# A change to a kernel

A Trainium2 kernel in raw Bass. Each change is traced through the code before it is run; then its result is given, and at the end why.

## The inputs

From the reference program:

~~~python
D_MODEL = 1024
BATCH = 1
SEQ = 256
DEPTH = 1
GRID_W = 64
CTX_LEN = 256
N_HEADS = 6
QK_NOPE_DIM = 128
QK_ROPE_DIM = 64
V_HEAD_DIM = 128
Q_LORA_RANK = 384
KV_LORA_RANK = 256
MLA_WIDTH = N_HEADS * V_HEAD_DIM
FOURIER_GROUPS = 4
FOURIER_GROUP_DIM = 64
FOURIER_WIDTH = FOURIER_GROUPS * FOURIER_GROUP_DIM
MIX_WIDTH = MLA_WIDTH + FOURIER_WIDTH
IN_PROJ_WIDTH = FOURIER_WIDTH + Q_LORA_RANK + KV_LORA_RANK + QK_ROPE_DIM
ROPE_BASE = 10000.0
Q_BLOCK = 128
N_EXPERTS = 32
TOP_K = 4
D_FF = 1024
SWIGLU_LIMIT = 7.0
SWIGLU_ALPHA = 1.702
EXPERT_BLOCK = 128
RMS_EPS = 1e-6
N_MOD = 6
D_A = D_MODEL // 2
GMLP_GROUPS = 4
GMLP_CHUNK = 128
D_B = D_MODEL // 2
CONV_WIDTH = 31
HEAD_DIM = 64
N_HEADS_2 = D_MODEL // 128
D_C = N_HEADS_2 * HEAD_DIM
MOBA_BLOCK = 256
MOBA_TOPK = 3
Q_CHUNK = 128
N_BRANCH = 3
D_BRANCH = 512
W_IN_COLS = 3 * D_A + 3 * D_B + 4 * D_C + N_BRANCH * D_MODEL
ALPHA = (2 * DEPTH) ** 0.25
BETA = (8 * DEPTH) ** -0.25
LN_EPS = 1e-5
DEPTH_3 = 2
N_MOD_3 = 9
def setup_inputs(seed=0):
    out = dict(first_inputs(seed))
    for name, value in second_inputs(seed + 1).items():
        if name != "x":
            out[name + "_2"] = value
    for name, value in third_inputs(seed + 2).items():
        if name != "x":
            out[name + "_3"] = value
    return out
def setup_inputs(seed=0):
    import zlib
    import numpy as np
    out = dict(_drawn_inputs(seed))
    spreads = {}
    factors = {'norm_ffn_post': 2.742,
     'norm_q_lat': 6.343,
     'b_gate': 8.0,
     'b_up': 8.0,
     'b_down': 8.0,
     'mod_b_3': 5.453,
     'norm_g_3': 3.539,
     'pool_scale_3': 6.277,
     'diff_lambda_3': 8.0,
     'diff_subln_g_3': 7.573}
    for name, (base, spread) in spreads.items():
        noise = np.random.default_rng([zlib.crc32(name.encode()), seed]).standard_normal(out[name].shape)
        drawn = base * np.exp(spread * noise) if base else spread * noise
        out[name] = jnp.asarray(drawn.astype(out[name].dtype))
    for name, factor in factors.items():
        out[name] = (out[name] * factor).astype(out[name].dtype)
    return out
~~~

## The kernel

This version passes the check below. Parts that the changes do not touch are left out, as marked.

~~~python
from contextlib import ExitStack, contextmanager
import concourse.bass as bass
import numpy as np
from concourse import mybir
F32 = mybir.dt.float32
F32R = mybir.dt.float32r
I32 = mybir.dt.int32
ALU = mybir.AluOpType
ACT = mybir.ActivationFunctionType
AX = mybir.AxisListType.X
P = 128
D = 1024
SEQ = 256
TT = SEQ // P
KT = D // P
RMS_EPS = 1e-6
LN_EPS = 1e-5
PIECE = 1024
H_MLA, NOPE, ROPE, VDIM = 6, 128, 64, 128
# ... lines 20 to 24 left out
SLOTS = 64
# ... lines 26 to 37 left out
VECTORS = [
    [("norm_attn_pre", 8), ("norm_ffn_pre", 8), ("norm_q_lat", 3), ("norm_kv_lat", 2)],
    [("conv_b_2", 4), ("cv_ln_g_2", 4), ("cv_ln_b_2", 4), ("norm_g_3", 48), ("diff_subln_g_3", 1)],
    [("mod_b_3", 144)], [("conv_w_2", 124)], [("b_gate", 256)], [("b_up", 256)],
]
CONDITIONS = ("c", "c_ctx", "c_3")
class Signal:
    def __init__(self, nc, name, unit=1):
        self.sem, self.unit = nc.alloc_semaphore(name=name), unit
        self.sent, self.seen, self.turn, self.base = 0, {}, 0, 0
    def up(self):
        self.sent += self.unit
        return self.sem, self.unit
    def own(self, back=0):
        return self.sem, self.turn + (self.sent - back * self.unit)
    def next(self, eng, n=1):
        who = eng.engine
        self.seen[who] = self.seen.get(who, self.base) + n * self.unit
        return self.sem, self.turn + self.seen[who]
    def passed(self, eng, n):
        self.next(eng, n)
    def catch_up(self, eng, back=0):
        self.seen[eng.engine] = self.sent - back * self.unit
    def ahead(self, n=1):
        return self.sem, self.base + n * self.unit
# ... lines 63 to 65 left out
        before = [(s.sent, s.seen.get(eng.engine, s.base)) for s, _ in per_turn]
# ... lines 67 to 77 left out
class Core:
    def __init__(self, ctx, nc, ins, out):
        self.nc, self.ins, self.out, self.ctx = nc, ins, out, ctx
        self.bank = [ctx.enter_context(nc.psum_tensor(f"bank{b}", [P, 512], F32)) for b in range(8)]
        self.filled = [Signal(nc, f"filled{b}") for b in range(8)]
        self.emptied = [Signal(nc, f"emptied{b}") for b in range(8)]
        sb = lambda name, shape: ctx.enter_context(nc.sbuf_tensor(name, shape, F32))
        self.stage_signals = []
        self.x = sb("x", [P, TT, D])
        self.hT = sb("hT", [P, KT, SEQ])
        self.ident = sb("ident", [P, P])
        self.ones = sb("ones", [P, P])
        self.vec, n = {}, 0
        for group in VECTORS:
# ... lines 92 to 94 left out
        self.cols = sb("cols", [P, n])
        self.cact = sb("cact", [P, KT])
        self.sq = sb("sq", [P, TT, 2])
        self.spare_column = sb("spare_column", [P, 1])
    def hold(self, name, shape):
        return self.ctx.enter_context(self.nc.sbuf_tensor(name, shape, F32, side="right"))
    def load_root(self, act):
        self.nc.scalar.activation(self.spare_column[:], self.ones[:, 0:1], ACT.Sqrt)
    def warm(self, pe, b, n):
        for _ in range(n):
            self.nc.tensor.matmul(self.bank[b][:, 0:P], self.ones[:], self.ones[:], start=True, stop=True)
# ... lines 106 to 109 left out
    def first_w_in_2(self, sp):
        w_in = self.ins["w_in_2"].rearrange("(k p) n -> p k n", p=P)
# ... lines 112 to 114 left out
    def column(self, name, at=0, n=1):
        a = self.vec[name] + at
        return self.cols[:, a:a + n]
    def claim(self, pe, b):
        if self.filled[b].sent:
            pe.wait_ge(self.emptied[b].sem, self.filled[b].turn + self.filled[b].sent)
    def read(self, eng, b):
        return self.emptied[b].sem, self.filled[b].turn + self.filled[b].seen[eng.engine]
    def copied(self, pe, *banks):
        for b in banks:
            pe.wait_ge(self.emptied[b].sem, self.filled[b].turn + self.filled[b].sent)
class Stage:
    def __init__(self, core, name):
        self.core, self.nc, self.name, self.ctx = core, core.nc, name, ExitStack()
# ... lines 129 to 135 left out
    def sb(self, name, shape, dtype=F32):
        return self.ctx.enter_context(self.nc.sbuf_tensor(f"{self.name}_{name}", shape, dtype))
    def sem(self, name, unit=1):
        signal = Signal(self.nc, f"{self.name}_{name}", unit)
        self.core.stage_signals.append(signal)
        return signal
    def landed(self, name):
# ... lines 143 to 158 stand in the diff
        self.zeroed, self.conditioned = st.sem("pad_zeroed"), st.sem("conditioned")
    def sync_conditions(self, sp):
        for k, name in enumerate(CONDITIONS):
# ... lines 162 to 177 stand in the diff
    def scalar(self, act):
        nc, core = self.nc, self.core
        act.wait_ge(*self.c_in.next(act, len(CONDITIONS)))
        act.wait_ge(*self.zeroed.next(act))
        for k in range(2):
# ... lines 183 to 202 stand in the diff
        for h in range(2):
            o = slice(h * half, (h + 1) * half)
            if first and j == 0 and bias is not None:
                op = vec.scalar_tensor_tensor(dst[:, o], src[:, j, o], c[:, j:j + 1], bias[:, o], ALU.mult, ALU.add)
# ... lines 207 to 215 left out
class SideSums:
    def __init__(self, st, w, first, n_pieces, acc, n_turns, slot=None, bias=None):
        self.st, self.rows, self.acc, self.first = st, KT // 2, acc, first
        self.per_turn = n_pieces // n_turns
        self.n_pieces, self.before, self.n_turns = n_pieces, n_pieces % n_turns, n_turns
# ... lines 221 to 223 left out
        self.w_in = [st.landed(f"side_in{s}") for s in range(2)]
        self.w_used = [st.sem(f"side_used{s}") for s in range(2)]
        self.step = st.sem("side_step")
        self.b_row, self.bias = bias, None
        self.b_in, self.zeroed = st.landed("side_b_in"), st.sem("side_zeroed")
# ... lines 229 to 232 left out
    def gpsimd(self, pool, ready=None):
# ... lines 234 to 268 left out
class Norm:
    def __init__(self, st, x, hT, scale=None, shift=None, tag="", normalise=False, xn=None,
                 squared=False):
        self.st, self.x, self.hT, self.scale, self.shift = st, x, hT, scale, shift
        self.normalise, self.squared = normalise or scale is not None, squared
        self.sum_sq = st.sem(f"sum_sq{tag}")
        self.total, self.root = st.sem(f"total{tag}"), st.sem(f"root{tag}")
        self.normed = st.sem(f"normed{tag}")
        self.inv = st.sem(f"inv{tag}")
        self.hT_dve, self.hT_act = st.sem(f"hT_dve{tag}"), st.sem(f"hT_act{tag}")
        if self.normalise:
            self.xn = st.sb(f"xn{tag}", [P, TT, D]) if xn is None else xn
            self.small = st.sb(f"small{tag}", [P, 4 * TT])
        else:
            self.xn = x
    def scalar(self, act):
        self.scalar_rows(act)
        self.scalar_columns(act)
# ... lines 287 to 297 left out
        nc, core = self.st.nc, self.st.core
# ... lines 299 to 311 left out
    def vector(self, dve):
        self.vector_rows(dve)
        self.vector_columns(dve)
    def vector_rows(self, dve):
        vec = self.st.nc.vector
# ... lines 317 to 332 left out
        nc, core = self.st.nc, self.st.core
# ... lines 334 to 346 left out
    def tensor(self, pe, wait=True):
        nc, core = self.st.nc, self.st.core
# ... lines 349 to 364 left out
class RmsResidual:
    def __init__(self, st, banks, row, y, junk):
        self.st, self.banks, self.row, self.y, self.junk = st, banks, row, y, junk
        self.small = st.sb("post_small", [P, 4, TT])
        self.sq = st.sb("post_sq", [P, TT, 2])
        self.squared, self.total, self.root, self.inv, self.added = [st.sem(f"post_{n}") for n in (
            "squared", "total", "root", "inv", "added")]
# ... lines 372 to 375 left out
    def scalar(self, act):
        core, run = self.st.core, self.st.nc.scalar.activation
        core.load_root(act)
        for t, n, b, o in self.parts():
            act.wait_ge(*core.filled[b].next(act))
            run(self.junk[:, t, o], core.bank[b][:], ACT.Square, accum_out=self.sq[:, t, n:n + 1])\
                .then_inc(*self.squared.up())
            if n:
                act.wait_ge(*self.total.next(act))
                run(self.small[:, 1, t:t + 1], self.small[:, 0, t:t + 1], ACT.Sqrt, scale=1.0 / D)\
                    .then_inc(*self.root.up())
        squares_of_x(core, act, self.added, self.banks)
    def vector(self, dve):
        core, vec, small = self.st.core, self.st.nc.vector, self.small
        for t, n, b, o in self.parts():
# ... lines 391 to 400 left out
            dve.wait_ge(*core.read(dve, b))
            vec.tensor_tensor(core.x[:, t, o], core.x[:, t, o], self.y[:, t, o], ALU.add).then_inc(*self.added.up())
def squares_of_x(core, act, added, banks):
    for t in range(TT):
        for n in range(2):
            act.wait_ge(*added.next(act))
            core.nc.scalar.activation(core.bank[banks[2 * t + n]][:], core.x[:, t, n * 512:(n + 1) * 512], ACT.Square,
                                      accum_out=core.sq[:, t, n:n + 1])
def mla(core):
    nc, ins = core.nc, core.ins
    tab = ins["tables"]
    with Stage(core, "mla") as st:
        win = st.sb("win", [P, KT * D])
        w_in = win[:, 0:KT * W_IN1].rearrange("p (k n) -> p k n", n=W_IN1)
        w_out = win[:, :].rearrange("p (k n) -> p k n", n=D)
        wq = st.sb("wq", [P, QT, H_MLA * (NOPE + ROPE)])
        wkv = st.sb("wkv", [P, KVT, H_MLA * (NOPE + VDIM)])
        wf = st.sb("wf", [P, 2, P])
        tabs = st.sb("tabs", [P, AT["upper"] - AT["cos1"]])
# ... lines 420 to 426 stand in the diff
        brows = st.sb("brows", [P, 512])
        sums = st.sb("sums", [P, 2, 2 * PIECE])
        sums_in = st.landed("sums_in")
        pre = {name: core.column(name, 0, KT) for name in ("norm_attn_pre", "norm_ffn_pre")}
        def load_chunk(sp, c):
            pair, j = c // KT, c % KT
            sp.dma_start(wm[c % RING][:], ins["w_mod"].rearrange("(p j) n -> p j n", j=KT)
                         [:, j, pair * 2 * PIECE:(pair + 1) * 2 * PIECE]).then_inc(*wm_in[c % RING].up())
        def use_chunk(pe, j):
            b = 4
            pe.wait_ge(*wm_in[j % RING].next(pe))
            if j == 0:
                core.claim(pe, b)
            for g in range(4):
                last = nc.tensor.matmul(core.bank[b][32 * g:32 * g + 32, :], core.cpad[:, j, :],
                                        wm[j % RING][:, g * 512:(g + 1) * 512], start=j == 0, stop=j == KT - 1)
            last.then_inc(*(core.filled[b] if j == KT - 1 else wm_used[j % RING]).up())
# ... lines 444 to 452 left out
        def turn_rows(pe, b):
            for j in range(4):
                last = nc.tensor.transpose(core.bank[b][:, j * P:(j + 1) * P], brows[:, j * P:(j + 1) * P],
                                           core.ident[:])
            last.then_inc(*core.filled[b].up())
        def mod_columns(b, piece, which):
# ... lines 459 to 518 stand in the diff
            def _(dve):
# ... lines 520 to 561 stand in the diff
            wide = TT * (FOUR + Q_RANK + KV_RANK)
            lat = s1.sb("lat", [P, wide + TT * KV_RANK])
            px = lat[:, 0:wide].rearrange("p (t n) -> p t n", t=TT)
            pc = lat[:, wide:].rearrange("p (t n) -> p t n", t=TT)
# ... lines 566 to 573 left out
            mixT = s1.sb("mixT", [P, KT, SEQ])
            kT = [s1.sb(f"kT{i}", [P, 2 * SEQ]) for i in range(2)]
# ... lines 576 to 580 left out
            apost = ctx_hT[:].rearrange("p k n -> p (k n)")[:, 0:D]
            hidden = core.hT[:].rearrange("p k n -> p (k n)").rearrange("p (t d) -> p t d", t=TT)
            post = RmsResidual(s1, (3, 4, 5, 6), apost, hidden, ctx_x)
            w_out_in, gain_in = s1.landed("w_out_in"), s1.landed("gain_in")
# ... lines 585 to 590 stand in the diff
            SC = float(NOPE + ROPE) ** -0.5
            latents = [px[:, t, FOUR:FOUR + Q_RANK] for t in range(TT)] + \
                      [px[:, t, FOUR + Q_RANK:] for t in range(TT)] + [pc[:, t, :] for t in range(TT)]
            BLOCKS = [(i, t) for t in range(TT) for i in range(2)]
            wq_heads = wq[:].rearrange("p k (h c) -> p k h c", c=NOPE + ROPE)
            wm_used_early = [w.sent - w.seen.get(nc.sync.engine, 0) for w in wm_used]
            at = {}
            def fill(last, b, what):
                last.then_inc(*core.filled[b].up())
                at[what] = b, core.filled[b].sent
            def ready(eng, what):
                b, n = at[what]
                eng.wait_ge(core.filled[b].sem, n)
                return core.bank[b]
            def free(what):
                return core.emptied[at[what][0]].up()
            def taken(eng, *whats):
                for what in whats:
                    b, n = at[what]
                    eng.wait_ge(core.emptied[b].sem, n)
# ... lines 611 to 616 stand in the diff
                    wm_used[s].passed(sp, wm_used_early[s])
# ... lines 618 to 645 stand in the diff
                        last = nc.tensor.matmul(bank[7][:, t * 256:(t + 1) * 256], ctx_hT[:, k, t * P:(t + 1) * P],
                                                w_in[:, k, FOUR + Q_RANK:FOUR + Q_RANK + KV_RANK],
                                                start=k == 0, stop=k == KT - 1)
                fill(last, 7, "pc")
                pe.wait_ge(*small_in.next(pe, 7))
# ... lines 651 to 822 left out
            def _(dve):
# ... lines 824 to 827 left out
                def chunks(count):
                    for _ in range(count):
                        add_chunk(dve, next(todo))
                def take_px(t):
                    src = ready(dve, ("px", t, 0))
                    vec.tensor_copy(px[:, t, 0:448], src[:, 0:448]).then_inc(*free(("px", t, 0)))
                def normalise(first, end, sizes):
                    dve.wait_ge(*lat_sq.next(dve, end - first))
                    for a, b, size in sizes:
                        op = vec.tensor_scalar(stat[:, 6 + a:6 + b], stat[:, a:b], 1.0 / size, RMS_EPS, ALU.mult, ALU.add)
                    op.then_inc(*lat_mean.up())
                    dve.wait_ge(*lat_root.next(dve))
                    vec.reciprocal(stat[:, 18 + first:18 + end], stat[:, 12 + first:12 + end]).then_inc(*lat_inv.up())
                    dve.wait_ge(*lat_inv.own())
# ... lines 842 to 851 stand in the diff
                vec.tensor_copy(pc, src[:].rearrange("p (t n) -> p t n", t=TT)).then_inc(*free("pc"))
                for g in range(2):
                    src = ready(dve, ("dft", g))
                    vec.tensor_copy(fa[:, g, :], src[:]).then_inc(*free(("dft", g)))
                normalise(4, 6, ((4, 6, KV_RANK),))
                dve.wait_ge(*small_in.next(dve, 7))
                taken(dve, "kr")
                src = ready(dve, "kr_turned")
                vec.tensor_tensor(rot[:, 1, :], src[:, 0:SEQ], sin, ALU.mult).then_inc(*free("kr_turned"))
# ... lines 861 to 864 left out
                for b, fs in ((2, (0, 1)), (3, (2,))):
# ... lines 866 to 869 left out
                    op.then_inc(*free(("qlT", b)))
# ... lines 871 to 894 left out
                def finish(p):
                    for i, t in BLOCKS:
                        n = (2 * p + i) * TT + t
                        taken(dve, ("scores", p, i, t))
                        vec.reciprocal(soft[:, 3, n:n + 1], soft[:, 2, n:n + 1]).then_inc(*step.up())
                        dve.wait_ge(*step.own())
                        vec.tensor_scalar(prob[i][:, t, :], prob[i][:, t, :], soft[:, 3, n:n + 1], None, ALU.mult)\
                            .then_inc(*normed.up())
                def take_out(p):
                    src = ready(dve, ("out", p))
                    vec.tensor_copy(mixT[:, 2 * p:2 * p + 2, :], src[:].rearrange("p (i n) -> p i n", i=2))\
                        .then_inc(*free(("out", p)))
                chunks(3)
                take_q(0)
                take_v(0)
                rotate(0)
# ... lines 911 to 919 stand in the diff
                rotate(1)
                take_v(3)
                chunks(2)
# ... lines 923 to 934 left out
                vec.scalar_tensor_tensor(core.mod1[:, 5, :], src[:, KT:2 * KT], 1.0, pre["norm_ffn_pre"],
                                         ALU.add, ALU.mult).then_inc(*free("columns"))
# ... lines 937 to 945 left out
            def _(act):
                run = nc.scalar.activation
                def squares(first, end):
                    for i in range(first, end):
                        junk = kT[i % 2][:, 0:latents[i].shape[-1]]
                        if i >= 2:
                            act.wait_ge(*lat_sq.own(1))
                        run(junk, latents[i], ACT.Square, accum_out=stat[:, i:i + 1]).then_inc(*lat_sq.up())
# ... lines 954 to 962 stand in the diff
                for rows in range(2):
                    for half in range(2):
                        op = run(kr[rows * ROPE:(rows + 1) * ROPE, half * SEQ:(half + 1) * SEQ],
# ... lines 966 to 971 stand in the diff
                gain = core.column("norm_kv_lat", 0, KVT)
                for f in range(KVT):
                    src = ready(act, ("kvT", f))
                    run(kvT[:, f, :], src[:], ACT.Identity, scale=gain[:, f:f + 1]).then_inc(*free(("kvT", f)))
                def keys(h):
                    src = ready(act, ("keys", h))
                    run(kT[h % 2][:], src[:], ACT.Copy).then_inc(*free(("keys", h)))
                def take_v(t):
                    src = ready(act, ("v", t, 0))
                    run(v[:, t, 0:3 * VDIM], src[:, 0:3 * VDIM], ACT.Copy).then_inc(*free(("v", t, 0)))
                def exponents(p):
                    for i, t in BLOCKS:
                        n = (2 * p + i) * TT + t
                        act.wait_ge(*top.next(act))
                        run(prob[i][:, t, :], core.bank[at["scores", p, i, t][0]][:], ACT.Exp, bias=soft[:, 1, n:n + 1],
                            scale=SC, accum_out=soft[:, 2, n:n + 1]).then_inc(*free(("scores", p, i, t)))
# ... lines 988 to 1015 left out
class FirstItem:
    def __init__(self, st):
        self.h_rows = st.sb("h_rows", [P, TT, D])
        self.choice = st.sb("choice", [P, TT, SLOTS])
        self.x_rows, self.xs = st.sb("x_rows", [P, 512]), st.sb("xs", [P, KT * SLOTS])
        self.slot_no = st.sb("slot_no", [P, 2 * SLOTS])
        self.bd = st.sb("bd", [E, D])
        self.post = st.sb("post", [P, D])
        self.bias_in, self.post_in = st.landed("bias_in"), st.landed("post_in")
def adjacent(j):
    first = j // ROWS * ROWS * P + j % ROWS
    return slice(first, first + (P - 1) * ROWS + 1, ROWS)
def route(core, item, gatesT, info, first_slot, expert_of, weights_of, n_items, ends_of, weights):
    nc, ins = core.nc, core.ins
    N = ITEMS + 1
    with Stage(core, "route") as st:
# ... lines 1032 to 1034 left out
        w_in, b_in, small_in = st.landed("w_in"), st.landed("b_in"), st.landed("small_in")
# ... lines 1036 to 1040 left out
        some, need, neg_top, total, inv = [st.sb(n, [P, TT]) for n in ("some", "need", "neg_top", "total", "inv")]
        rounds, ends, past = [st.sb(n, [P, E]) for n in ("rounds", "ends", "past")]
        over_by = st.sb("over_by", [P, E, 4])
        column = st.sb("column", [P, 3])
        diagonal = st.sb("diagonal", [P, 2, N])
        owner = st.sb("owner", [P, N])
        step, topped, exped, gated, masked, chosen, listed = [st.sem(n) for n in (
            "step", "topped", "exped", "gated", "masked", "chosen", "listed")]
# ... lines 1049 to 1224 left out
    def __init__(self, st):
        self.nc, self.ins, self.parts = st.nc, st.core.ins, KT // ROWS
        self.raw = [st.sb(f"raw{i}", [P, ROWS, D]) for i in range(3 * self.parts)]
        self.landed = [st.sem(f"landed{i}").sem for i in range(3 * self.parts)]
    def load(self, sp, which, m, free=None):
        which = which if not isinstance(which, int) else slice(which, which + 1)
# ... lines 1231 to 1237 left out
def experts_tiled(core, item, y, gatesT, info, first_slot, expert_of, weights_of, n_items, ends_of, weights):
    nc, ins = core.nc, core.ins
    PARTS, C, HALF = KT // ROWS, 512, 64
    PIECES = 3 * PARTS
    raw, landed = weights.raw, weights.landed
# ... lines 1243 to 1246 left out
        gate, up, sig, act_s = [st.sb(n, [P, KT * SLOTS]) for n in ("gate", "up", "sig", "act_s")]
# ... lines 1248 to 1254 left out
        sem = lambda n: st.sem(n).sem
# ... lines 1256 to 1263 left out
        own = sem("own")
# ... lines 1265 to 1268 left out
        tiles = lambda a: a[:].rearrange("p (j h s) -> p j h s", h=2, s=SLOTS)
# ... lines 1270 to 1305 left out
            def up(e, expert):
                after(pe, u_taken, e)
                product(expert, 1, U, lambda kt: tiles(xs)[:, kt % 4, kt // 4, :])
# ... lines 1309 to 1475 left out
    nc, ins = core.nc, core.ins
# ... lines 1477 to 1487 left out
        core.ring = core.hold("ring", [P, 2, 4096])
        core.slot_in = [Signal(nc, f"slot_in{s}", 16) for s in range(2)]
        experts_tiled(core, item, y, gatesT, info, first_slot, expert_of, weights_of, n_items, ends_of, weights)
def second(core):
    nc, ins = core.nc, core.ins
    tab = ins["tables"]
    with Stage(core, "second") as st:
        pT = core.big
        A_U, A_V, A_G, B_VAL, B_GLU, B_G, C_Q, C_K, C_V, C_G, MERGE = range(0, 44, 4)
        tiles = lambda a, n=4: pT[:, a:a + n, :]
# ... lines 1498 to 1506 left out
        rows = st.sb("rows", [P, 3, 512])
# ... lines 1508 to 1527 left out
        S = {n: st.sem(n) for n in ("padded", "sig_glu", "conv", "silu_a", "silu_b", "silu_c", "var", "dev",
                                       "av_ready", "step", "z_ready", "neg_top", "exped", "prob_ready",
                                       "centred", "squared", "chan_var", "chan_dev", "scaled", "cv_ready", "yb_ready",
                                       "mixed", "out_var", "out_dev", "added")}
        slopes = [2.0 ** -(8.0 * (h + 1) / H2) for h in range(H2)]
        SC = DH2 ** -0.5
        block = st.block()
        w_in = ins["w_in_2"].rearrange("(k p) n -> p k n", p=P)
# ... lines 1536 to 1915 left out
    def __init__(self, core):
        flat = core.big[:].rearrange("p a b -> p (a b)")
        self.ins = core.ins
        self.wgu = flat[:, 0:8192].rearrange("p (s m k n) -> p s m k n", s=2, m=2, k=KT)
        self.wd = flat[:, 8192:12288].rearrange("p (s f n) -> p s f n", s=2, f=2)
        self.spare = flat[:, 12288:16384]
        self.gu_in = [Signal(core.nc, f"gu_in{s}", 16) for s in range(2)]
        self.wd_in = [Signal(core.nc, f"wd_in{s}", 16) for s in range(2)]
# ... lines 1924 to 1939 left out
class Seven:
    ORDER = ("p1", "p2", "p4", "p5", "p6", "p7", "p3")
    HALF = KT // 2
    def __init__(self, st, hT, turned, sums):
        self.st, self.nc, self.hT, self.t, self.s = st, st.nc, hT, turned, sums
        self.t_ready, self.summed, self.p1_ready = [st.sem(n) for n in ("t_ready", "summed", "p1_ready")]
        self.step = st.sem("seven_step")
    def vector_tokens(self, dve):
        core, half = self.st.core, self.HALF
# ... lines 1949 to 1961 left out
        half, s = self.HALF, self.s
# ... lines 1963 to 1971 left out
        core, half, t, s, hT = self.st.core, self.HALF, self.t, self.s, self.hT
        block = lambda f, r: lambda m, k: w[:, m, half * r + k, f * P:(f + 1) * P]
        total = lambda i: lambda m, k: s[:, i, m, k, :]
# ... lines 1975 to 1979 left out
        tokens, sums = {"p4": 3, "p7": 1}, {"p5": 1, "p6": 2, "p3": 1}
# ... lines 1981 to 1998 left out
    def scalar(self, act, out):
        core = self.st.core
        act.wait_ge(*core.filled[4].next(act))
        self.nc.scalar.activation(out[:, 0, :, 0:P], core.bank[4][:, 0:2 * P].rearrange("p (m n) -> p m n", m=2),
                                  ACT.Copy).then_inc(*self.p1_ready.up())
    def vector(self, dve, out, u):
        core, vec, step = self.st.core, self.nc.vector, self.step
# ... lines 2006 to 2028 left out
def ffn(core, layer, which, scale, shift, gate, beside=None, following=None, early=None, finish=()):
    nc, ins = core.nc, core.ins
# ... lines 2031 to 2044 left out
        wd_used, silu_ready, act_ready, step, added = [st.sem(n) for n in (
            "wd_used", "silu_ready", "act_ready", "step", "added")]
# ... lines 2047 to 2054 left out
        sums = beside and beside[3]
# ... lines 2056 to 2088 left out
            def up(s, first=False):
                pe.wait_ge(*gu_in[s].next(pe, 2))
                seven.tensor(pe, wgu[:, s], first)
# ... lines 2092 to 2229 left out
def residual(core, dve, gate, junk, added, banks=range(4)):
# ... lines 2231 to 2239 left out
    def __init__(self, core, st):
        self.core, self.ins = core, core.ins
        G = len(WINDOWS)
        self.means, self.means_in = st.sb("pool_means", [P, TT, G, SEQ]), st.landed("means_in")
# ... lines 2244 to 2314 left out
def diff_attention(core, wqk, qk_in, scale, shift, gate):
    nc, ins = core.nc, core.ins
    SC = DH3 ** -0.5
# ... lines 2318 to 2816 left out
~~~

## The check

Each version is built for the chip and then run in the instruction-level simulator with its race detector on. The run must end, and the outputs must be finite and agree with the reference within bounds. A version can fail by a data race, a semaphore race, a deadlock, NaN or inf, wrong values, a read of memory that it has not written, or a refusal by the build. The simulator fills memory that was never written with NaN and refuses most reads of bytes that still belong to an earlier tile.

## Change 1, to the kernel above

~~~diff
--- before.py
+++ after.py
@@ -143,16 +143,37 @@
         return self.sem(name, 16)
     def block(self):
         return self.ctx.enter_context(self.nc.Block())
+class RowTiles:
+    def __init__(self, core, st, groups, home):
+        self.core, self.tiles = core, []
+        for group in groups:
+            total, first = sum(r for _, r in group), core.vec[group[0][0]]
+            for a in range(0, total, P):
+                n = len(self.tiles)
+                self.tiles.append((home[:, n, :], st.landed(f"rows{n}"), min(P, total - a), first + a, group, a))
+    def sync(self, sp):
+        for tile, landed, rows, _, group, a in self.tiles:
+            r = 0
+            if len(group) == 1:
+                src = self.core.ins[group[0][0]]
+                sp.dma_start(tile[0:rows, :], src[a:a + rows, :]).then_inc(*landed.up())
+            else:
+                for name, n in group:
+                    sp.dma_start(tile[r:r + n, :], self.core.ins[name]).then_inc(*landed.up())
+                    r += n
+    def tensor(self, pe, b, first, end):
+        at = self.tiles[first][3]
+        for tile, landed, rows, column, group, _ in self.tiles[first:end]:
+            pe.wait_ge(*landed.next(pe, len(group)))
+            last = self.core.nc.tensor.transpose(self.core.bank[b][:, column - at:column - at + rows], tile[0:rows, :],
+                                                 self.core.ident[0:rows, 0:rows])
+        return last
+    def columns(self, first, end):
+        return self.tiles[first][3], self.tiles[end - 1][3] + self.tiles[end - 1][2]
 class Constants:
     def __init__(self, core, st):
         self.core, self.nc, self.ins = core, core.nc, core.ins
-        self.tiles = []
-        for group in VECTORS:
-            total, first = sum(r for _, r in group), core.vec[group[0][0]]
-            for a in range(0, total, P):
-                rows = min(P, total - a)
-                self.tiles.append((st.sb(f"rows{len(self.tiles)}", [P, P]), st.landed(f"rows{len(self.tiles)}"), rows,
-                                   first + a, group, a))
+        self.rows = RowTiles(core, st, VECTORS[:1], st.sb("rows", [P, 1, P]))
         self.ident_in = st.landed("ident_in")
         self.c_in = st.landed("c_in")
         self.craw = st.sb("craw", [P, len(CONDITIONS), KT])
@@ -162,16 +183,6 @@
             sp.dma_start(self.craw[:, k, :], self.ins[name]).then_inc(*self.c_in.up())
         sp.dma_start(self.core.ident[:], self.ins["tables"][:, AT["ident"]:AT["ident"] + P])\
             .then_inc(*self.ident_in.up())
-    def sync_rows(self, sp):
-        for tile, landed, rows, _, group, a in self.tiles:
-            r = 0
-            if len(group) == 1:
-                src = self.ins[group[0][0]]
-                sp.dma_start(tile[0:rows, :], src[a:a + rows, :]).then_inc(*landed.up())
-            else:
-                for name, n in group:
-                    sp.dma_start(tile[r:r + n, :], self.ins[name]).then_inc(*landed.up())
-                    r += n
     def gpsimd(self, pool):
         self.nc.gpsimd.memset(self.core.ones[:], 1.0)
         self.nc.gpsimd.memset(self.core.cpad[:], 0.0).then_inc(*self.zeroed.up())
@@ -183,20 +194,13 @@
             nc.scalar.activation(core.cpad[:, :, k], self.craw[:, k, :], ACT.Silu).then_inc(*self.conditioned.up())
         nc.scalar.activation(core.cact[:], self.craw[:, 2, :], ACT.Silu)
     def tensor(self, pe):
-        nc, core = self.nc, self.core
-        for n, (tile, landed, rows, _, group, _) in enumerate(self.tiles):
-            b = 5 + n % 3
-            pe.wait_ge(*landed.next(pe, len(group)))
-            core.claim(pe, b)
-            nc.tensor.transpose(core.bank[b][:, 0:rows], tile[0:rows, :], core.ident[0:rows, 0:rows])\
-                .then_inc(*core.filled[b].up())
+        self.core.claim(pe, 5)
+        self.rows.tensor(pe, 5, 0, 1).then_inc(*self.core.filled[5].up())
     def vector(self, dve):
-        nc, core = self.nc, self.core
-        for n, (_, _, rows, first, _, _) in enumerate(self.tiles):
-            b = 5 + n % 3
-            dve.wait_ge(*core.filled[b].next(dve))
-            nc.vector.tensor_copy(core.cols[:, first:first + rows], core.bank[b][:, 0:rows])\
-                .then_inc(*core.emptied[b].up())
+        first, end = self.rows.columns(0, 1)
+        dve.wait_ge(*self.core.filled[5].next(dve))
+        self.nc.vector.tensor_copy(self.core.cols[:, first:end], self.core.bank[5][:, 0:end - first])\
+            .then_inc(*self.core.emptied[5].up())
 def add_rows(dve, signal, c, src, dst, first=True, before=(None, None), bias=None):
     vec, half, done = dve, PIECE // 2, list(before)
     for j in range(src.shape[1]):
@@ -420,7 +424,8 @@
         table = lambda name: tabs[:, AT[name] - AT["cos1"]:AT[name] - AT["cos1"] + TABLES[name]]
         ctx_x = st.sb("ctx_x", [P, TT, D])
         ctx_hT = st.sb("ctx_hT", [P, KT, SEQ])
-        small_in, w_in_in = st.landed("small_in"), st.landed("w_in_in")
+        small_in, w_in_in = st.landed("small_in"), [st.landed(f"w_in_in{i}") for i in range(2)]
+        ctx_in = st.landed("ctx_in")
         RING = 3
         wm = [st.sb(f"wm{i}", [P, 2 * PIECE]) for i in range(RING)]
         wm_in, wm_used = [[st.landed(f"wm_in{i}") for i in range(RING)], [st.sem(f"wm_used{i}") for i in range(RING)]]
@@ -459,60 +464,58 @@
             return core.bank[b][:].rearrange("p (j q h r) -> p q r h j", j=4, q=2, h=2)[:, piece, which]
         by_half = lambda a: a.rearrange("p (h j) -> p h j", h=2)
         with Stage(core, "mla_norm") as s0:
-            x_in, ctx_in, brows_in = s0.landed("x_in"), s0.landed("ctx_in"), s0.landed("brows_in")
+            x_in, brows_in = s0.landed("x_in"), s0.landed("brows_in")
             prep = Constants(core, s0)
             nx = Norm(s0, core.x, core.hT, normalise=True)
-            nctx = Norm(s0, ctx_x, ctx_hT, tag="c", normalise=True)
-            zeroed, rows_ready, step, columns = [s0.sem(n) for n in ("zeroed", "rows_ready", "step", "columns")]
+            zeroed, sums_zeroed, columns = [s0.sem(n) for n in ("zeroed", "sums_zeroed", "columns")]
             block = s0.block()
             @block.sync
             def _(sp):
                 prep.sync_conditions(sp)
                 sp.dma_start(core.x[:], ins["x"]).then_inc(*x_in.up())
                 load_chunk(sp, 0)
-                sp.dma_start(ctx_x[:], ins["ctx"]).then_inc(*ctx_in.up())
-                load_chunk(sp, 1)
-                prep.sync_rows(sp)
-                load_chunk(sp, 2)
                 sp.wait_ge(*zeroed.next(sp))
                 for which in range(2):
                     sp.dma_start(brows[which:P:32, :], ins["b_mod"][0:4, :]).then_inc(*brows_in.up())
+                load_chunk(sp, 1)
+                prep.rows.sync(sp)
+                load_chunk(sp, 2)
                 for c in range(RING, KT):
                     sp.wait_ge(*wm_used[c % RING].next(sp))
                     load_chunk(sp, c)
-                sp.dma_start(w_in, ins["w_in"].rearrange("(k p) n -> p k n", p=P)).then_inc(*w_in_in.up())
+                for i in range(2):
+                    sp.dma_start(w_in[:, 4 * i:4 * i + 4, :],
+                                 ins["w_in"].rearrange("(k p) n -> p k n", p=P)[:, 4 * i:4 * i + 4, :])\
+                        .then_inc(*w_in_in[i].up())
+                sp.dma_start(ctx_x[:], ins["ctx"]).then_inc(*ctx_in.up())
                 sp.dma_start(tabs[:], tab[:, AT["cos1"]:AT["upper"]]).then_inc(*small_in.up())
                 sp.dma_start(wq[:], ins["w_q_up"].rearrange("(k p) n -> p k n", p=P)).then_inc(*small_in.up())
                 sp.dma_start(wkv[:], ins["w_kv_up"].rearrange("(k p) n -> p k n", p=P)).then_inc(*small_in.up())
                 for g in range(4):
                     o = (g % 2) * 64
                     sp.dma_start(wf[o:o + 64, g // 2, o:o + 64], ins["w_fourier"][g]).then_inc(*small_in.up())
+                sp.wait_ge(*sums_zeroed.next(sp))
                 for pair in range(2):
                     sp.dma_start(sums[0:1, pair, :], ins["b_mod"][4 * pair + 4:4 * pair + 8, :]
                                  .rearrange("(o a) n -> o (a n)", o=1)).then_inc(*sums_in.up())
             @block.gpsimd
             def _(pool):
                 prep.gpsimd(pool)
+                nc.gpsimd.memset(brows[:], 0.0).then_inc(*zeroed.up())
                 nc.gpsimd.memset(wf[:], 0.0)
-                nc.gpsimd.memset(sums[:], 0.0)
-                nc.gpsimd.memset(brows[:], 0.0).then_inc(*zeroed.up())
+                nc.gpsimd.memset(sums[:], 0.0).then_inc(*sums_zeroed.up())
             def modulated(eng, first, run):
-                eng.wait_ge(*columns.next(eng, 3))
-                eng.wait_ge(*core.emptied[5].ahead(len(prep.tiles) // 3 + 1))
-                for hT, m in ((core.hT, 0), (ctx_hT, 2)):
-                    for j in range(first, first + 4):
-                        run(hT[:, j, :], core.mod1[:, m + 1, j:j + 1], core.mod1[:, m, j:j + 1])
+                eng.wait_ge(*columns.next(eng, 2))
+                for j in range(first, first + 4):
+                    run(core.hT[:, j, :], core.mod1[:, 1, j:j + 1], core.mod1[:, 0, j:j + 1])
             @block.scalar
             def _(act):
                 prep.scalar(act)
                 act.wait_ge(*x_in.next(act))
                 nx.scalar(act)
-                act.wait_ge(*ctx_in.next(act))
-                nctx.scalar(act)
-                for n in (nx, nctx):
-                    act.wait_ge(*n.hT_act.own())
+                act.wait_ge(*nx.hT_act.own())
                 for b in (2, 3):
-                    act.wait_ge(*core.emptied[b].ahead(2))
+                    act.wait_ge(*core.emptied[b].ahead(1))
                 modulated(act, 4, lambda a, scale, shift: nc.scalar.activation(a, a, ACT.Identity, scale=scale,
                                                                                 bias=shift))
             @block.vector
@@ -520,42 +523,38 @@
                 dve.wait_ge(*x_in.next(dve))
                 nx.vector(dve)
                 prep.vector(dve)
-                dve.wait_ge(*ctx_in.next(dve))
-                nctx.vector(dve)
                 for b in (0, 1):
-                    dve.wait_ge(*core.emptied[b].ahead(2))
-                for n in (nx, nctx):
-                    dve.wait_ge(*n.hT_dve.own())
+                    dve.wait_ge(*core.emptied[b].ahead(1))
+                dve.wait_ge(*nx.hT_dve.own())
                 dve.wait_ge(*brows_in.next(dve, 2))
-                for b in (5, 6, 7):
-                    dve.wait_ge(*core.read(dve, b))
+                dve.wait_ge(*core.read(dve, 5))
                 dve.wait_ge(*core.filled[4].next(dve))
                 nc.vector.tensor_tensor(brows[:], core.bank[4][:], brows[:], ALU.add)\
                     .then_inc(*core.emptied[4].up())
                 dve.wait_ge(*core.filled[5].next(dve))
-                for which in range(2):
+                def columns_of(which):
                     nc.vector.tensor_copy(by_half(core.mod1[:, 2 * which, :]), mod_columns(5, 0, which))\
                         .then_inc(*columns.up())
-                    op = nc.vector.scalar_tensor_tensor(by_half(core.mod1[:, 2 * which + 1, :]), mod_columns(5, 1, which),
-                                                        1.0, by_half(pre["norm_attn_pre"]), ALU.add, ALU.mult)
-                    op.then_inc(*(core.emptied[5] if which else columns).up())
+                    return nc.vector.scalar_tensor_tensor(by_half(core.mod1[:, 2 * which + 1, :]),
+                                                          mod_columns(5, 1, which), 1.0, by_half(pre["norm_attn_pre"]),
+                                                          ALU.add, ALU.mult)
+                columns_of(0).then_inc(*columns.up())
                 modulated(dve, 0, lambda a, scale, shift: nc.vector.tensor_scalar(a, a, scale, shift, ALU.mult, ALU.add))
+                columns_of(1).then_inc(*core.emptied[5].up())
             @block.tensor
             def _(pe):
                 pe.wait_ge(*prep.ident_in.next(pe))
                 pe.wait_ge(*prep.conditioned.next(pe, 2))
                 use_chunk(pe, 0)
-                nx.tensor(pe)
+                nx.tensor(pe, wait=False)
                 use_chunk(pe, 1)
                 prep.tensor(pe)
-                use_chunk(pe, 2)
-                nctx.tensor(pe)
-                for c in range(3, KT):
+                for c in range(2, KT):
                     use_chunk(pe, c)
+                core.warm(pe, 7, 4)
                 core.copied(pe, 4)
                 core.claim(pe, 5)
                 turn_rows(pe, 5)
-                core.copied(pe, 7)
                 core.warm(pe, 7, 9)
         with Stage(core, "mla_heads") as s1:
             PAIRS = H_MLA // 2
@@ -585,6 +584,10 @@
             kr_done = s1.sem("kr_done")
             lat_sq, lat_mean, lat_root, lat_inv = [s1.sem(f"lat_{n}") for n in ("sq", "mean", "root", "inv")]
             lat_done = s1.sem("lat_done")
+            ctx_sq, ctx_total, ctx_root, ctx_inv, ctx_normed = [s1.sem(f"ctx_{n}") for n in (
+                "sq", "total", "root", "inv", "normed")]
+            ctx_stat = s1.sb("ctx_stat", [P, 10])
+            late_rows = RowTiles(core, s1, VECTORS[1:], mixT[:].rearrange("p k n -> p (k n)").rearrange("p (i n) -> p i n", n=P))
             q_ready = s1.sem("q_ready")
             top, normed = s1.sem("top"), s1.sem("normed")
             step = s1.sem("step")
@@ -611,6 +614,7 @@
             block = s1.block()
             @block.sync
             def _(sp):
+                late_rows.sync(sp)
                 for c in range(KT, KT + RING):
                     load_chunk(sp, c)
                 for s in range(RING):
@@ -618,28 +622,47 @@
                 for c in range(KT + RING, 3 * KT):
                     sp.wait_ge(*wm_used[c % RING].next(sp))
                     load_chunk(sp, c)
-                sp.wait_ge(*core.filled[5].ahead(1))
-                sp.wait_ge(*core.filled[7].ahead(1))
+                sp.wait_ge(*core.filled[5].ahead(2))
+                sp.wait_ge(*core.filled[7].ahead(2))
                 sp.dma_start(apost, ins["norm_attn_post"].partition_broadcast(P)).then_inc(*gain_in.up())
                 sp.dma_start(w_out, ins["w_out"].rearrange("(k p) n -> p k n", p=P)).then_inc(*w_out_in.up())
             @block.tensor
             def _(pe):
                 bank = core.bank
-                pe.wait_ge(*w_in_in.next(pe))
-                for t in range(TT):
-                    for n in range(2):
-                        b = 2 * t + n
-                        core.claim(pe, b)
-                        for k in range(KT):
-                            last = nc.tensor.matmul(bank[b][:, 0:448], core.hT[:, k, t * P:(t + 1) * P],
-                                                    w_in[:, k, n * 448:(n + 1) * 448], start=k == 0, stop=k == KT - 1)
-                        fill(last, b, ("px", t, n))
+                for half in range(2):
+                    pe.wait_ge(*w_in_in[half].next(pe))
+                    for t in range(TT):
+                        for n in range(2):
+                            b = 2 * t + n
+                            if half == 0:
+                                core.claim(pe, b)
+                            for k in range(4 * half, 4 * half + 4):
+                                last = nc.tensor.matmul(bank[b][:, 0:448], core.hT[:, k, t * P:(t + 1) * P],
+                                                        w_in[:, k, n * 448:(n + 1) * 448], start=k == 0, stop=k == KT - 1)
+                            if half:
+                                fill(last, b, ("px", t, n))
+                        if half and t == 0:
+                            for b in range(4, 8):
+                                core.claim(pe, b)
+                            for u in range(TT):
+                                pe.wait_ge(*ctx_normed.next(pe))
+                                for b in range(4, 8):
+                                    for h in range(2):
+                                        j = 2 * (b - 4) + h
+                                        last = nc.tensor.transpose(bank[b][:, h * SEQ + u * P:h * SEQ + (u + 1) * P],
+                                                                   ctx_x[:, u, j * P:(j + 1) * P], core.ident[:])
+                                    if u:
+                                        fill(last, b, ("ctx", b))
+                taken(pe, *[("ctx", b) for b in range(4, 8)])
                 core.claim(pe, 5)
                 for k in range(KT):
                     for s, src in enumerate((core.hT, ctx_hT)):
                         last = nc.tensor.matmul(bank[5][s * ROPE:(s + 1) * ROPE, 0:SEQ], w_in[:, k, W_IN1 - ROPE:W_IN1],
                                                 src[:, k, :], start=k == 0, stop=k == KT - 1)
                 fill(last, 5, "kr")
+                for b, first, end in ((4, 0, 4), (6, 4, 8)):
+                    core.claim(pe, b)
+                    fill(late_rows.tensor(pe, b, first, end), b, ("rows", b))
                 core.claim(pe, 7)
                 for t in range(TT):
                     for k in range(KT):
@@ -842,10 +865,25 @@
                     for i in range(first, end):
                         vec.tensor_scalar(latents[i], latents[i], stat[:, 18 + i:19 + i], None, ALU.mult)\
                             .then_inc(*lat_done.up())
+                dve.wait_ge(*ctx_sq.next(dve, 4))
+                vec.scalar_tensor_tensor(ctx_stat[:, 4:6], ctx_stat[:, 0:2], RMS_EPS * D, ctx_stat[:, 2:4], ALU.add, ALU.add)\
+                    .then_inc(*ctx_total.up())
+                dve.wait_ge(*ctx_root.next(dve))
+                vec.reciprocal(ctx_stat[:, 8:10], ctx_stat[:, 6:8]).then_inc(*ctx_inv.up())
+                dve.wait_ge(*ctx_inv.own())
+                for t in range(TT):
+                    vec.tensor_scalar(ctx_x[:, t, :], ctx_x[:, t, :], ctx_stat[:, 8 + t:9 + t], None, ALU.mult)\
+                        .then_inc(*ctx_normed.up())
                 take_px(0)
+                for b in (5, 7):
+                    src = ready(dve, ("ctx", b))
+                    for h in range(2):
+                        j = 2 * (b - 4) + h
+                        op = vec.tensor_scalar(ctx_hT[:, j, :], src[:, h * SEQ:(h + 1) * SEQ], core.mod1[:, 3, j:j + 1],
+                                               core.mod1[:, 2, j:j + 1], ALU.mult, ALU.add)
+                    op.then_inc(*free(("ctx", b)))
+                take_px(1)
                 chunks(3)
-                take_px(1)
-                chunks(2)
                 normalise(0, 4, ((0, 2, Q_RANK), (2, 4, KV_RANK)))
                 chunks(1)
                 src = ready(dve, "pc")
@@ -911,9 +949,9 @@
                 src = ready(dve, "mixed")
                 vec.tensor_copy(mixT[:, H_MLA:, :], src[:].rearrange("p (g n) -> p g n", g=2)).then_inc(*free("mixed"))
                 take_v(1)
-                chunks(1)
+                chunks(2)
                 maxima(0)
-                chunks(1)
+                chunks(2)
                 finish(0)
                 take_q(1)
                 take_v(2)
@@ -954,9 +992,26 @@
                 def root(first, end):
                     act.wait_ge(*lat_mean.next(act))
                     run(stat[:, 12 + first:12 + end], stat[:, 6 + first:6 + end], ACT.Sqrt).then_inc(*lat_root.up())
+                act.wait_ge(*ctx_in.next(act))
+                for n in range(2):
+                    for t in range(TT):
+                        if n:
+                            act.wait_ge(*ctx_sq.own(1))
+                        run(kT[t][:], ctx_x[:, t, n * 512:(n + 1) * 512], ACT.Square,
+                            accum_out=ctx_stat[:, 2 * n + t:2 * n + t + 1]).then_inc(*ctx_sq.up())
+                act.wait_ge(*ctx_total.next(act))
+                run(ctx_stat[:, 6:8], ctx_stat[:, 4:6], ACT.Sqrt, scale=1.0 / D).then_inc(*ctx_root.up())
                 for t in range(TT):
                     src = ready(act, ("px", t, 1))
                     run(px[:, t, 448:], src[:, 0:448], ACT.Copy).then_inc(*free(("px", t, 1)))
+                    if t == 0:
+                        for b in (4, 6):
+                            src = ready(act, ("ctx", b))
+                            for h in range(2):
+                                j = 2 * (b - 4) + h
+                                op = run(ctx_hT[:, j, :], src[:, h * SEQ:(h + 1) * SEQ], ACT.Identity,
+                                         scale=core.mod1[:, 3, j:j + 1], bias=core.mod1[:, 2, j:j + 1])
+                            op.then_inc(*free(("ctx", b)))
                 taken(act, *[("px", t, n) for t in range(TT) for n in range(2)])
                 squares(0, 4)
                 src = ready(act, "kr")
@@ -966,6 +1021,9 @@
                                  src[half * ROPE:(half + 1) * ROPE, 0:SEQ], ACT.Copy)
                 op.then_inc(*free("kr"))
                 root(0, 4)
+                for b, first, end in ((4, 0, 4), (6, 4, 8)):
+                    src, (at0, at1) = ready(act, ("rows", b)), late_rows.columns(first, end)
+                    run(core.cols[:, at0:at1], src[:, 0:at1 - at0], ACT.Copy).then_inc(*free(("rows", b)))
                 taken(act, "pc")
                 squares(4, 6)
                 root(4, 6)
~~~

### Trace

1. The diff in order.
 - `RowTiles` replaces the tile loops of `Constants`. `prep.rows` takes `VECTORS[:1]` in a `[P,1,P]` tile and uses bank 5 only.
 - `w_in_in` becomes two signals, and `ctx_in` moves to the outer stage.
 - s0 sync is reordered. The `brows` DMAs come early, `w_in` is split in two, `ctx_x` loads late, and a `sums_zeroed` wait is added before the `sums` DMAs.
 - s0 gpsimd is reordered: `brows`, `wf`, `sums`.
 - s0 scalar, vector and tensor lose the context norm. Waits go from `ahead(2)` to `ahead(1)`, and `columns` waits go from 3 to 2.
 - s1 gains `ctx_*` signals, `ctx_stat`, and `late_rows` inside `mixT`.
 - s1 sync issues `late_rows` and waits for `filled[5]` and `filled[7]` `.ahead(2)`.
 - s1 tensor splits the px product in halves, transposes the context into banks 4..7, and transposes rows into banks 4 and 6.
 - s1 vector and scalar take those banks; chunk counts move.

2. Sizes of `late_rows`. Group 1 has 4+4+4+48+1 = 61 rows, one tile. `mod_b_3` gives 128 and 16, `conv_w_2` gives 124, `b_gate` gives two of 128, and `b_up` gives two of 128. That is 8 tiles; `mixT` viewed as 2048/128 has 16 places. Bank 4 receives 61+128+16+124 = 329 columns and bank 6 receives 512, exactly one 2 KiB bank. `prep.rows` holds 8+8+3+2 = 21 rows, one tile with four DMAs, and `landed.next(pe, len(group))` waits for all four. Shapes are legal.

3. Are the `mixT` bytes overwritten while PE still needs them? DVE writes `mixT` after `ready(dve, "mixed")` and `ready(dve, ("out", p))`. The row transposes precede the `pc` product on PE. The fills of `mixed` and `out` lie in left-out lines, but they follow `fill(last, 7, "pc")`, since no other fill of them is printed earlier. Matmuls complete in program order by the Trainium skill's TensorE page, so those waits cover the transposes.

4. s0 sync against s0 gpsimd. The pool now runs:
 `prep.gpsimd(pool)`
 `nc.gpsimd.memset(brows[:], 0.0).then_inc(*zeroed.up())`
 `nc.gpsimd.memset(wf[:], 0.0)`
 `nc.gpsimd.memset(sums[:], 0.0).then_inc(*sums_zeroed.up())`
 Sync waits `zeroed` = 1, then sends the two `brows` DMAs. The `brows` pair is ordered. The `sums` pair is ordered by `sp.wait_ge(*sums_zeroed.next(sp))`.

5. What orders `wf`? Its DMAs are `sp.dma_start(wf[o:o + 64, g // 2, o:o + 64], ...)`, g = 0..3. They stand after the `wkv` DMA and before the `sums_zeroed` wait. In the old code `wf` was cleared before the `brows` memset that raised `zeroed`. Now the `wf` memset carries no increment and comes after that increment. So `zeroed` = 1 says nothing about `wf`, and the increment that follows it is awaited only after all four `wf` DMAs have been issued.

6. Could another wait of sync imply the memset? Sync also waits `wm_used[c % RING]` for c = 3..7. These come from PE chunks 0..4. PE waits `ident_in`, `conditioned`, the `wm_in` slots, `prep.rows` and whatever `nx.tensor` needs. `conditioned` comes from ACT, which waits `self.zeroed`, the pad signal raised in `prep.gpsimd` before `brows` is even cleared. `brows` is read by PE only in `turn_rows`, after the last chunk. Nothing on ACT, DVE or PE in the printed code waits for a pool instruction later than `brows`. No path leads from the `wf` memset to the `wf` DMAs.

7. Do the two touch the same bytes? The memset covers `wf[:]`, [128, 2, 128]. DMA g = 0 writes partitions 0..63, plane 0, columns 0..63; g = 3 writes partitions 64..127, plane 1, columns 64..127. All four lie inside the memset. A late memset would erase Fourier weights. In usual timing the memset finishes long before, since five chunk loads gate the DMAs, so values would likely be right; the accesses are nevertheless unordered. This is a write-write race.

8. s0 counts. `columns` gets two increments from `columns_of(0)`, then one from `columns_of(1)`; `columns.next(eng, 2)` is met by the first two only, as the third comes later on DVE, after DVE's own wait. ACT modulates `hT` 4..7 with mod1 rows 0 and 1, which are the awaited ones. `use_chunk` takes chunks 0, 1, 2..7 and matches the loads. Warming bank 7 clashes with no printed reader once the row copies from banks 6 and 7 are gone.

9. Context norm in s1. ACT waits `ctx_in`, then does four squares; the second use of each `kT[t]` waits `ctx_sq.own(1)`, at values 1 and 2, the required earlier write in each case. DVE waits 4, forms `ctx_stat[:, 4:6]` and raises `ctx_total`; ACT takes the root, DVE inverts after `ctx_root`, waits `ctx_inv.own()` and scales `ctx_x`. Landing of `ctx_x` reaches DVE through ACT. The later `squares(0, 4)` reuse of `kT` follows `ctx_total`, which follows all four squares.

10. Does PE deadlock at `ctx_normed`? At half 1, t = 0, banks 0 and 1 are filled before PE waits for it. DVE reaches the scaling before `take_px(0)`, so it needs nothing from PE. Then ACT takes ctx banks 4 and 6 after px(0,1), and DVE takes 5 and 7 after `take_px(0)`. `taken(pe, ...)` gates the reads of `ctx_hT`. The cycle closes without a hang.

11. `filled[5].ahead(2)` counts ctx, kr; `filled[7].ahead(2)` counts ctx, pc. The latter covers the last printed `ctx_hT` product before `apost` overwrites it. Row banks 4 and 6 are claimed after ACT frees the context; ACT copies 329 and 512 columns. Chunk counts lose two early and gain two later, so the total holds.

12. Weighing. The other changes close on the printed lines. The unordered pair is the pool's `memset(wf[:], 0.0)` against the four `wf` DMAs, present on every schedule and visible to a race detector, whereas damage to values needs unlikely timing. The forecast is a data race on `wf` in the first stage.

Verdict before the run: it fails with a data race (chance of passing: 5 in 100).

### Result

The version failed with a data race.

~~~text
RaceCondition: Single-core race (core 0)
WRITE(mla_wf) without proper synchronization with prior op WRITE(mla_wf) which is Pool instruction #8, but this WRITE is only synchronized with Pool instructions through #7. The current op is SDMA packets on HWDGE queue of SP (qSPDynamicHW) engines 0,1,2,3,4,5,6,7,8,9,10,11,12,13,14,15 (#25 on engine 0).
Prior Instruction I-95 :  PL Memset out=[dt.float32@mla_wf_set:[[256, 128], [1, 256]]] mode=Const constant=0 
Current Instruction I-83 :  SP DMACopy out=[dt.float32@mla_wf_set:[[256, 64], [1, 64]]] in=[dt.float32@in_w_fourier_set:[[64, 64], [1, 64]]] queue=qSPDynamicHW mode=Copy oob_is_err=True cce_op=AluOpType.bypass single_packet=False ant_dge_precooked=False  update:S[mla_small_in]+=16
~~~

## Trying a fix

Steps 5 to 7 found this. Pool instruction #8 is `nc.gpsimd.memset(wf[:], 0.0)`; #7 is the `brows` memset behind `zeroed`, the last one SP has waited for when the `w_fourier` DMA starts. Taking the existing `sums_zeroed` wait before the DMAs keeps the early `brows` clear.

~~~diff
--- before.py
+++ after.py
@@ -492,8 +492,8 @@
                 sp.dma_start(wq[:], ins["w_q_up"].rearrange("(k p) n -> p k n", p=P)).then_inc(*small_in.up())
                 sp.dma_start(wkv[:], ins["w_kv_up"].rearrange("(k p) n -> p k n", p=P)).then_inc(*small_in.up())
+                sp.wait_ge(*sums_zeroed.next(sp))
                 for g in range(4):
                     o = (g % 2) * 64
                     sp.dma_start(wf[o:o + 64, g // 2, o:o + 64], ins["w_fourier"][g]).then_inc(*small_in.up())
-                sp.wait_ge(*sums_zeroed.next(sp))
                 for pair in range(2):
                     sp.dma_start(sums[0:1, pair, :], ins["b_mod"][4 * pair + 4:4 * pair + 8, :]
~~~

The `sums` memset follows the `wf` memset on the pool, and its increment now precedes the `wf` DMAs as well as the `sums` DMAs. The signal count stays one and the pool waits for nothing from SP there, so no deadlock arises. The first stop may have hidden a fault in the second stage, with its context transposes and rows in `mixT`; the printed counts there agree, but left-out lines keep some doubt. Chance of passing: 83 in 100.

The patched version passed the check.

The run confirms that the cause and the moved wait were right, and that no second fault shows in the simulator; the patched version was not run on a chip. It cures the fault and keeps every part of the change. The `wf` DMAs now wait for the `sums` memset too, which they do not need, so their possible overlap with that clear is given up. An increment on the `wf` memset itself, awaited by SP before the `wf` DMAs, would order them without that extra wait.

## Why change 1 failed

A signal covers nothing issued after the instruction that raises it: this follows from the code and the message. Before the change the clear of `wf` stood ahead of the `brows` memset, so `sp.wait_ge(*zeroed.next(sp))` protected the `wf` DMAs.

Both the `wf` and the `sums` memset cover whole tiles, so each Q7 core clears its share of `wf` before its share of `sums`. The Trainium skill's GPSIMD page says that completion needs all eight cores, with the writes landed.

A chip lacks the order too, so a late memset could erase Fourier weights. The five awaited chunk uses make that unlikely; not run.

The trace in hindsight. The forecast was right. Step 5 decided it, and step 6 rightly excluded a path through `wm_used`, whose waits for c = 3..7 answer chunks 0 to 4. Recounted and holding: 8 late tiles, 329 and 512 columns, three `columns` increments with two awaited, `ctx_sq.own(1)` at 1 and 2, and two chunks moved later. Steps 3 and 11 leaned on left-out tensor lines for later uses of `mixT` and the banks. The patched version, which differs only in the moved wait, passed, and so settles those and the deadlock question of step 10 for the simulator. Step 11 also took `filled[5].ahead(2)` to count from the second stage; the lines that would set `base` for that stage are left out, and the first stage already fills bank 5 twice, so the pass does not by itself show that reading. The wait on `filled[7]` alone covers the `pc` product, which PE issues after `kr`.

To carry over. When instructions are reordered around one that raises a signal, list every access on another queue that relied on that signal, and check that what it depends on is still covered by an increment awaited before it, on that signal or on another path.
